# Two-layer gated attention trunk with RMSNorm, rotary embedding and final norm

A Trainium2 kernel in Tile, and a series of changes to it. Each change is traced through the code, then its result is given.

The kernel keeps the residual stream `h` transposed in SBUF and runs two layers of key/value, query and gate projections, softmax attention and output projection. `load` issues every weight chunk from the sync queue as four `wraw` tiles in one fixed order, and `split` turns a chunk into a rounded part `whi` (ScalarE) and a remainder `wlo` (VectorE), so that three matmuls per product recover most of fp32 precision. Chunk 0 is `wkva` and `w[i]` becomes chunk `i + 1`; `jkv`, `jq`, `jz` and `jo` name the chunk each part of a layer splits. Matmul and transpose results pass through the PSUM tags `mm`, `tr`, `sc` and `o`, and ScalarE and VectorE evacuate them. Tile orders the work by the reads and writes of its tiles, by slot release and, within a tag, by the order in which the code first writes the tiles, while `at(...)` sets only priorities.

## The inputs

The reference program's inputs, by name, type and shape:

~~~text
x: float32 [1, 256, 1024]
norm_g: float32 [2, 1024]
w_in_a: float32 [1, 1024, 2304]
sinks_a: float32 [1, 16]
w_in_b: float32 [1, 1024, 2560]
w_out: float32 [2, 1024, 1024]
final_g: float32 [1024]
~~~

## The kernel

This version passes the check below.

~~~python
from contextlib import ExitStack, contextmanager
import numpy as np
import concourse.bass as bass
import concourse.tile as tile
from concourse import mybir
from concourse._compat import with_exitstack
F32 = mybir.dt.float32
F32R = mybir.dt.float32r
AF = mybir.ActivationFunctionType
OP = mybir.AluOpType
S, D, H, HD, P = 256, 1024, 16, 64, 128
KT = D // P
T = S // P
TCX = dict(schedule_with_timeline_sim=True)
KS = 2
PRI = dict(skv=-8, kv=1, sq0=2, q0=5, sz0=8, z0=30, a00=20, a01=22, sq1=10, q1=40, a10=42, a11=44, sz1=41, z1=50,
           so0=48, o0=60, so1=61, o1=70)
EPS = 1e-5
NEG = -1e30
@with_exitstack
def trunk(ctx: ExitStack, tc: tile.TileContext, xT, gv, sinks, consts, wkva, w, outT):
    nc = tc.nc
    const = ctx.enter_context(tc.tile_pool(name="const", bufs=1))
    wp = ctx.enter_context(tc.tile_pool(name="wp", bufs=4))
    act = ctx.enter_context(tc.tile_pool(name="act", bufs=1))
    work = ctx.enter_context(tc.tile_pool(name="work", bufs=2))
    psum = ctx.enter_context(tc.tile_pool(name="psum", bufs=2, space=bass.MemoryType.PSUM))
    @contextmanager
    def at(p):
        old = tc.cur_priority
        tc.cur_priority = int(p * 1000)
        yield
        tc.cur_priority = old
    h = const.tile([P, KT, S], F32)
    g = const.tile([P, 3, KT], F32)
    nc.scalar.dma_start(g, gv)
    for i in range(4):
        nc.scalar.dma_start(h[:, 2 * i:2 * i + 2], xT[:, 2 * i:2 * i + 2])
    cst = const.tile([P, 896], F32)
    nsink = const.tile([P, H], F32)
    ident = cst[:, 0:128]
    cs = cst[:, 128:384].rearrange("p (c t d) -> p c t d", c=2, t=T)
    mask = {0: cst[:, 640:896], 1: cst[:, 384:640]}
    m0 = cst[:, 768:896]
    chunks = []
    def load(src):
        n = src.shape[-1]
        t = []
        for i in range(KT // KS):
            r = wp.tile([P, KS, n], F32, name="wraw", bufs=4)
            nc.sync.dma_start(r, src[:, KS * i:KS * i + KS])
            t.append(r)
        chunks.append(t)
    def split(j):
        hi, lo = [], []
        for r in chunks[j]:
            n = r.shape[-1]
            a = wp.tile([P, KS, n], F32R, name="whi", bufs=6)
            b = wp.tile([P, KS, n], F32R, name="wlo", bufs=6)
            nc.scalar.activation(a, r, AF.Copy)
            nc.vector.tensor_sub(b, r, a.bitcast(F32))
            for k in range(KS):
                hi.append(a[:, k])
                lo.append(b[:, k])
        return hi, lo
    load(wkva)
    nc.scalar.dma_start(cst, consts)
    nc.scalar.dma_start(nsink, sinks)
    for j in range(w.shape[0]):
        load(w[j])
    ones = const.tile([P, 2], F32)
    nc.vector.memset(ones, 1.0)
    mhalf = const.tile([P, T], F32)
    nc.vector.memset(mhalf, -0.5)
    sink = const.tile([P, H], F32)
    nc.vector.tensor_copy(sink, nsink)
    nc.vector.tensor_scalar(nsink, sink, -1.0, None, op0=OP.mult)
    acc = {}
    def split_h(layer, k):
        hi = act.tile([P, S], F32R, name=f"hh{k}")
        lo = act.tile([P, S], F32R, name=f"hl{k}")
        gc = g[:, layer, k:k + 1]
        nc.scalar.activation(hi, h[:, k], AF.Copy, scale=gc)
        nc.vector.scalar_tensor_tensor(lo, h[:, k], gc, hi.bitcast(F32), op0=OP.mult, op1=OP.subtract)
        return hi, lo
    def square(layer, k):
        q = work.tile([P, S], F32, name="sq", bufs=4)
        nc.scalar.activation(q, h[:, k], AF.Square)
        if k < 6 and k % 3:
            nc.gpsimd.tensor_add(acc[layer][-1], acc[layer][-1], q)
        else:
            acc.setdefault(layer, []).append(q)
    def stats(layer):
        a = acc[layer]
        ps = psum.tile([P, T, 2], F32, name="tr")
        for t in range(T):
            for i in range(len(a)):
                nc.tensor.matmul(ps[:, t], a[i][:, t * P:(t + 1) * P], ones, start=i == 0, stop=i == len(a) - 1)
        ms = work.tile([P, T], F32, name="ms")
        nc.vector.tensor_scalar(ms, ps[:, :, 0], 1.0 / D, EPS, op0=OP.mult, op1=OP.add)
        r = work.tile([P, T], F32, name="rstd")
        nc.gpsimd.tensor_tensor(r, ms, mhalf, op=OP.pow)
        pr = psum.tile([P, S], F32, name="tr")
        for t in range(T):
            nc.tensor.matmul(pr[:, t * P:(t + 1) * P], r[:, t:t + 1].to_broadcast([P, P]), ident,
                             start=True, stop=True)
        return r, pr
    hs = [split_h(0, k) for k in range(KT)]
    for k in range(KT):
        square(0, k)
    for layer in range(2):
        nkv = 2 if layer == 0 else 4
        per = H // nkv
        if layer == 0:
            jq, jz, jo = [1, 3], [2, 4], [5, 6]
            jkv = 0
        else:
            jkv, jq, jz, jo = 7, [8, 10], [9, 11], [12, 13]
        def proj(hw, t, n):
            hi, lo = hw
            ps = psum.tile([P, n], F32, name="mm", bufs=3)
            for k in range(KT):
                xh = hs[k][0][:, t * P:(t + 1) * P]
                xl = hs[k][1][:, t * P:(t + 1) * P]
                nc.tensor.matmul(ps, xh, hi[k], start=k == 0, stop=False)
                nc.tensor.matmul(ps, xh, lo[k], start=False, stop=False)
                nc.tensor.matmul(ps, xl, hi[k], start=False, stop=k == KT - 1)
            return ps
        with at(100 * layer + PRI["skv"]):
            hw = split(jkv)
        tc.cur_priority = int(1000 * (100 * layer + PRI["kv"]))
        pkv = [proj(hw, t, 2 * nkv * HD) for t in range(T)]
        rstd, pr = stats(layer)
        rh = work.tile([P, S], F32, name="rh")
        nc.vector.tensor_scalar(rh, pr, 0.5, None, op0=OP.mult)
        csr = work.tile([P, 2, T, HD], F32, name="csr")
        for t in range(T):
            nc.vector.tensor_scalar(csr[:, :, t], cs[:, :, t], rstd[:, t:t + 1], None, op0=OP.mult)
        def rope(ps, t, n):
            pv = ps.rearrange("p (n d) -> p n d", d=HD)
            t1 = work.tile([P, n, HD], F32, name="t1")
            t2 = work.tile([P, n, HD], F32, name="t2")
            nc.vector.tensor_mul(t1, pv, csr[:, 0, t, None, :].to_broadcast([P, n, HD]))
            nc.vector.tensor_mul(t2, pv, csr[:, 1, t, None, :].to_broadcast([P, n, HD]))
            nc.vector.tensor_sub(t1[:, :, :32], t1[:, :, :32], t2[:, :, 32:])
            nc.vector.tensor_add(t1[:, :, 32:], t1[:, :, 32:], t2[:, :, :32])
            return t1
        vs = act.tile([P, T, nkv, HD], F32, name="vs")
        ks = act.tile([P, nkv, 2, S], F32R, name="ks")
        for t in range(T):
            ps = pkv[t]
            nc.scalar.activation(vs[:, t], ps[:, nkv * HD:].rearrange("p (n d) -> p n d", d=HD), AF.Copy,
                                 scale=rstd[:, t:t + 1])
            kr = rope(ps[:, :nkv * HD], t, nkv)
            kst = work.tile([P, nkv, 3, HD], F32R, name="kst")
            nc.scalar.activation(kst[:, :, 0], kr, AF.Copy)
            nc.vector.tensor_sub(kst[:, :, 1], kr, kst[:, :, 0].bitcast(F32))
            nc.gpsimd.tensor_copy(kst[:, :, 2], kst[:, :, 0].bitcast(F32))
            for n0 in range(0, nkv, 2):
                pt = psum.tile([P, 4, P], F32, name="tr")
                for n in range(2):
                    for f in range(2):
                        nc.tensor.transpose(pt[:, 2 * n + f],
                                            kst[:, n0 + n, f:f + 2].rearrange("p a d -> p (a d)").bitcast(F32), ident)
                nc.scalar.activation(ks[:, n0:n0 + 2, :, t * P:(t + 1) * P],
                                     pt.rearrange("p (n f) s -> p n f s", n=2), AF.Copy)
        gt = [(act.tile([P, S], F32R, name=f"gh{k}"), act.tile([P, S], F32R, name=f"gl{k}")) for k in range(KT)]
        sz = act.tile([P, KT, S], F32, name="sz")
        def q_part(c):
            with at(B + PRI["sq%d" % c]):
                hw = split(jq[c])
            qs = act.tile([P, 8, S], F32R, name="qs", bufs=2)
            for t in range(T):
                ps = proj(hw, t, 512)
                q = rope(ps, t, 8)
                qst = work.tile([P, 8, 2, HD], F32R, name="qst")
                nc.scalar.activation(qst[:, :, 0], q, AF.Copy)
                nc.gpsimd.tensor_sub(qst[:, :, 1], q, qst[:, :, 0].bitcast(F32))
                for n0 in range(0, 8, 4):
                    pt = psum.tile([P, 4, P], F32, name="tr")
                    for n in range(4):
                        nc.tensor.transpose(pt[:, n],
                                            qst[:, n0 + n].rearrange("p a d -> p (a d)").bitcast(F32), ident)
                    nc.scalar.activation(qs[:, n0:n0 + 4, t * P:(t + 1) * P], pt, AF.Copy)
            return qs
        def attn(c, b, qs):
            nk = (b + 1) * P
            mx = work.tile([P, 8], F32, name="mx")
            nm = work.tile([P, 8], F32, name="nm")
            rs = work.tile([P, 8], F32, name="rs")
            pT = [work.tile([P, 8, P], F32, name=f"pT{kt}") for kt in range(b + 1)]
            es = work.tile([P, 8], F32, name="es")
            for q4 in range(2):
                sm = work.tile([P, 4, nk], F32, name="sm")
                hsl = slice(4 * q4, 4 * q4 + 4)
                for n0 in range(0, 4, 2):
                    sc = psum.tile([P, 2, S], F32, name="sc")
                    for n in range(2):
                        hd = 4 * q4 + n0 + n
                        kv = (8 * c + hd) // per
                        for f in range(2):
                            nc.tensor.matmul(sc[:, n], qs[:, hd, b * P:(b + 1) * P], ks[:, kv, f],
                                             start=f == 0, stop=f == 1)
                    for n in range(2):
                        hd = 4 * q4 + n0 + n
                        nc.vector.tensor_tensor_reduce(
                            out=sm[:, n0 + n], in0=sc[:, n, :nk], in1=m0 if b == 0 else mask[layer], scale=1.0,
                            scalar=-3e38, op0=OP.add, op1=OP.max, accum_out=mx[:, hd:hd + 1])
                if layer == 0:
                    ns = nsink[:, 8 * c + 4 * q4:8 * c + 4 * q4 + 4]
                    nc.vector.scalar_tensor_tensor(nm[:, hsl], mx[:, hsl], -0.125, ns, op0=OP.mult, op1=OP.min)
                    nc.vector.tensor_add(es[:, hsl], nm[:, hsl], sink[:, 8 * c + 4 * q4:8 * c + 4 * q4 + 4])
                    nc.scalar.activation(es[:, hsl], es[:, hsl], AF.Exp)
                else:
                    nc.vector.tensor_scalar(nm[:, hsl], mx[:, hsl], -0.125, None, op0=OP.mult)
                for n in range(4):
                    hd = 4 * q4 + n
                    nc.scalar.activation(sm[:, n], sm[:, n], AF.Exp, bias=nm[:, hd:hd + 1], scale=0.125,
                                         accum_out=rs[:, hd:hd + 1])
                if layer == 0:
                    nc.vector.tensor_add(rs[:, hsl], rs[:, hsl], es[:, hsl])
                ri = work.tile([P, 4], F32, name="ri")
                nc.vector.reciprocal(ri, rs[:, hsl])
                nc.gpsimd.tensor_mul(sm, sm, ri[:, :, None].to_broadcast([P, 4, nk]))
                for kt in range(b + 1):
                    pt = psum.tile([P, 4, P], F32, name="tr")
                    for n in range(4):
                        nc.tensor.transpose(pt[:, n], sm[:, n, kt * P:(kt + 1) * P], ident)
                    if kt == 0:
                        nc.scalar.activation(pT[kt][:, hsl], pt, AF.Copy)
                    else:
                        nc.vector.tensor_copy(pT[kt][:, hsl], pt)
            po = psum.tile([P, 4, P], F32, name="o", bufs=1)
            nv = 8 // per if per < 8 else 1
            for v in range(nv):
                kv = (8 * c) // per + v
                np_ = 4 // nv
                for par in range(2):
                    for kt in range(b + 1):
                        nc.tensor.matmul(po[64 * par:64 * par + 64, v * np_:(v + 1) * np_], vs[:, kt, kv],
                                         pT[kt][:, v * per + par:(v + 1) * per:2], start=kt == 0, stop=kt == b)
            return po
        def zproj(c):
            with at(B + PRI["sz%d" % c]):
                hi, lo = split(jz[c])
            with at(B + PRI["z%d" % c]):
                for f in range(4):
                    ps = psum.tile([P, S], F32, name="mm", bufs=3)
                    for k in range(KT):
                        wh = hi[k][:, f * P:(f + 1) * P]
                        wl = lo[k][:, f * P:(f + 1) * P]
                        nc.tensor.matmul(ps, wh, hs[k][0], start=k == 0, stop=False)
                        nc.tensor.matmul(ps, wh, hs[k][1], start=False, stop=False)
                        nc.tensor.matmul(ps, wl, hs[k][0], start=False, stop=k == KT - 1)
                    z = work.tile([P, S], F32, name="z")
                    th = work.tile([P, S], F32, name="th")
                    nc.vector.tensor_mul(z, ps, rh)
                    nc.scalar.activation(th, z, AF.Tanh)
                    nc.vector.scalar_tensor_tensor(sz[:, 4 * c + f], th, 1.0, z, op0=OP.add, op1=OP.mult)
        def gate(c, b, po):
            gf = work.tile([P, 4, P], F32, name="gf")
            sl = slice(b * P, (b + 1) * P)
            nc.vector.tensor_mul(gf, po, sz[:, 4 * c:4 * c + 4, sl])
            for f in range(4):
                gh, gl = gt[4 * c + f]
                nc.scalar.activation(gh[:, sl], gf[:, f], AF.Copy)
                nc.vector.tensor_sub(gl[:, sl], gf[:, f], gh[:, sl].bitcast(F32))
        B = 100 * layer
        def outp(c, last):
            with at(B + PRI["so%d" % c]):
                hi, lo = split(jo[c])
            with at(B + PRI["o%d" % c]):
                for dt in range(KT):
                    ps = psum.tile([P, S], F32, name="mm", bufs=3)
                    c0 = (dt % 4) * P
                    for k in range(4):
                        wh = hi[2 * k + dt // 4][:, c0:c0 + P]
                        wl = lo[2 * k + dt // 4][:, c0:c0 + P]
                        gh, gl = gt[4 * c + k]
                        nc.tensor.matmul(ps, wh, gh, start=k == 0, stop=False)
                        nc.tensor.matmul(ps, wh, gl, start=False, stop=False)
                        nc.tensor.matmul(ps, wl, gh, start=False, stop=k == 3)
                    nc.vector.tensor_add(h[:, dt], h[:, dt], ps)
                    if last:
                        if layer == 0:
                            nhs.append(split_h(1, dt))
                        square(layer + 1, dt)
        def attn_c(c, qs):
            for b in range(T):
                with at(B + PRI["a%d%d" % (c, b)]):
                    gate(c, b, attn(c, b, qs))
        nhs = []
        with at(B + PRI["q0"]):
            qs0 = q_part(0)
        zproj(0)
        attn_c(0, qs0)
        with at(B + PRI["q1"]):
            qs1 = q_part(1)
        zproj(1)
        attn_c(1, qs1)
        outp(0, False)
        outp(1, True)
        hs = nhs
    tc.cur_priority = 300000
    rstd, pr = stats(2)
    rb = work.tile([P, S], F32, name="rh")
    nc.vector.tensor_copy(rb, pr)
    for k in range(KT):
        o = act.tile([P, S], F32, name="of", tag=f"hh{k}")
        nc.vector.scalar_tensor_tensor(o, h[:, k], g[:, 2, k:k + 1], rb, op0=OP.mult, op1=OP.mult)
        nc.sync.dma_start(outT[:, k], o)
def _constants():
    pos = np.arange(S, dtype=np.float32)
    inv = (10000.0 ** (-np.arange(0, HD, 2) / HD)).astype(np.float32)
    ang = pos[:, None] * inv[None, :]
    c, s = np.cos(ang), np.sin(ang)
    tab = np.stack([np.concatenate([c, c], 1), np.concatenate([s, s], 1)])
    tab = tab.reshape(2, T, P, HD).transpose(2, 0, 1, 3).reshape(P, 2 * T * HD)
    i = np.arange(P)[:, None]
    j = np.arange(P)[None, :]
    low = np.where(j <= i, 0.0, NEG)
    upp = np.where(j > i, 0.0, NEG)
    return np.concatenate([np.eye(P), tab, np.zeros((P, P)), low, upp, low], 1).astype(np.float32)
def kernel(x, norm_g, w_in_a, sinks_a, w_in_b, w_out, final_g):
    import concourse.bacc as bacc
    from concourse.bass_utils import run_bass_kernel_spmd
    def pack(a):
        return a.reshape(KT, P, -1, 512).transpose(2, 1, 0, 3)
    def pack_out(a):
        return a.reshape(2, 4, P, 1024).transpose(0, 2, 1, 3).reshape(2, P, KT, 512)
    def heads(q, z):
        return np.stack([pack(q), pack(z)], 1).reshape(4, P, KT, 512)
    def feat(a):
        return a.reshape(-1, KT, P).transpose(2, 0, 1)
    x, norm_g, w_in_a, sinks_a, w_in_b, w_out, final_g = map(
        np.asarray, (x, norm_g, w_in_a, sinks_a, w_in_b, w_out, final_g))
    wa, wb = w_in_a[0], w_in_b[0]
    arrays = {
        "xT": x[0].T.reshape(KT, P, S).transpose(1, 0, 2),
        "gv": np.concatenate([feat(norm_g), feat(final_g)], 1),
        "sinks": np.broadcast_to(sinks_a, (P, H)),
        "consts": _constants(),
        "wkva": wa[:, 1024:1280].reshape(KT, P, 256).transpose(1, 0, 2),
        "w": np.concatenate([heads(wa[:, :1024], wa[:, 1280:]), pack_out(w_out[0]), pack(wb[:, 1024:1536]),
                             heads(wb[:, :1024], wb[:, 1536:]), pack_out(w_out[1])]),
    }
    arrays = {k: np.ascontiguousarray(v) for k, v in arrays.items()}
    nc = bacc.Bacc("TRN2", target_bir_lowering=False, num_devices=1)
    args = [nc.dram_tensor(k, v.shape, mybir.dt.from_np(v.dtype), kind="ExternalInput").ap()
            for k, v in arrays.items()]
    args.append(nc.dram_tensor("outT", (P, KT, S), F32, kind="ExternalOutput").ap())
    with tile.TileContext(nc, **TCX) as tc:
        trunk(tc, *args)
    r = run_bass_kernel_spmd(nc, [arrays], core_ids=[0])
    o = r.results[0]["outT"]
    return np.ascontiguousarray(o.transpose(1, 0, 2).reshape(D, S).T)[None]
~~~

## The check

Each version is built for the chip and then run in the instruction-level simulator with its race detector on. The run must end, and the outputs must be finite and agree with the reference within bounds. A version can fail by a data race (a PSUM bank conflict among them), a semaphore race, a deadlock, NaN or inf, wrong values, a read of memory that it has not written, or a refusal by the build. The simulator fills memory that was never written with NaN and refuses most reads of bytes that still belong to an earlier tile. Tile gives a tile its slot at its first write; tiles of one tag take their slots in the order in which the code first writes them, while other ready work may be reordered; a deadlock over slots is found when the kernel is built.

## Change 1, to the kernel above

~~~diff
--- before.py
+++ after.py
@@ -11,7 +11,6 @@
 S, D, H, HD, P = 256, 1024, 16, 64, 128
 KT = D // P
 T = S // P
-TCX = dict(schedule_with_timeline_sim=True)
 KS = 2
 PRI = dict(skv=-8, kv=1, sq0=2, q0=5, sz0=8, z0=30, a00=20, a01=22, sq1=10, q1=40, a10=42, a11=44, sz1=41, z1=50,
            so0=48, o0=60, so1=61, o1=70)
@@ -92,7 +91,7 @@
             acc.setdefault(layer, []).append(q)
     def stats(layer):
         a = acc[layer]
-        ps = psum.tile([P, T, 2], F32, name="tr")
+        ps = psum.tile([P, T, 2], F32, name="mm", bufs=3)
         for t in range(T):
             for i in range(len(a)):
                 nc.tensor.matmul(ps[:, t], a[i][:, t * P:(t + 1) * P], ones, start=i == 0, stop=i == len(a) - 1)
@@ -100,7 +99,7 @@
         nc.vector.tensor_scalar(ms, ps[:, :, 0], 1.0 / D, EPS, op0=OP.mult, op1=OP.add)
         r = work.tile([P, T], F32, name="rstd")
         nc.gpsimd.tensor_tensor(r, ms, mhalf, op=OP.pow)
-        pr = psum.tile([P, S], F32, name="tr")
+        pr = psum.tile([P, S], F32, name="mm", bufs=3)
         for t in range(T):
             nc.tensor.matmul(pr[:, t * P:(t + 1) * P], r[:, t:t + 1].to_broadcast([P, P]), ident,
                              start=True, stop=True)
@@ -349,7 +348,7 @@
     args = [nc.dram_tensor(k, v.shape, mybir.dt.from_np(v.dtype), kind="ExternalInput").ap()
             for k, v in arrays.items()]
     args.append(nc.dram_tensor("outT", (P, KT, S), F32, kind="ExternalOutput").ap())
-    with tile.TileContext(nc, **TCX) as tc:
+    with tile.TileContext(nc) as tc:
         trunk(tc, *args)
     r = run_bass_kernel_spmd(nc, [arrays], core_ids=[0])
     o = r.results[0]["outT"]
~~~

The change builds `TileContext` without `schedule_with_timeline_sim=True` and moves the two PSUM tiles of `stats`, `ps` and `pr`, from the `tr` tag to the `mm` tag with `bufs=3`. Two things are to be checked: whether `pr` can get an `mm` slot while both `pkv` tiles await `rstd`, and whether all PSUM tags together, with `mm` tiles of up to 512 columns, fit the eight banks.

In each layer the `mm` tiles are first written in code order: `pkv[0]`, `pkv[1]`, `ps`, `pr`. Earlier `mm` tiles from `outp` are freed by `nc.vector.tensor_add(h[:, dt], h[:, dt], ps)`. The `pkv` tiles stay live until the copy into `vs` and `rope` have read them, and both readers need `rstd`. The matmuls into `ps` read only `acc[layer]` and `ones`, and its one reader is the `tensor_scalar` that writes `ms`. That read frees the third slot, `pow` makes `r` from `ms` in SBUF, and `pr` enters the slot. `r` is the `rstd` that releases both `pkv` tiles, so no wait leads back to `pr`.

The largest tiles are `[P, 512]` for `mm`, `[P, 4, P]` for `tr` and `o`, and `[P, 2, S]` for `sc`. Each is 512 fp32 columns, or 2,048 bytes, one bank. The slots come to 3 + 2 + 2 + 1 = 8, the bank count on the Trainium skill's page "PSUM — Partial Sum Buffer". `TCX` goes together with its only use, and the data dependencies stay the same.

Verdict: it passes the check.

Result: the version passed the check.

## Change 2, to the kernel above

~~~diff
--- before.py
+++ after.py
@@ -11,7 +11,6 @@
 S, D, H, HD, P = 256, 1024, 16, 64, 128
 KT = D // P
 T = S // P
-TCX = dict(schedule_with_timeline_sim=True)
 KS = 2
 PRI = dict(skv=-8, kv=1, sq0=2, q0=5, sz0=8, z0=30, a00=20, a01=22, sq1=10, q1=40, a10=42, a11=44, sz1=41, z1=50,
            so0=48, o0=60, so1=61, o1=70)
@@ -326,10 +325,6 @@
     from concourse.bass_utils import run_bass_kernel_spmd
     def pack(a):
         return a.reshape(KT, P, -1, 512).transpose(2, 1, 0, 3)
-    def pack_out(a):
-        return a.reshape(2, 4, P, 1024).transpose(0, 2, 1, 3).reshape(2, P, KT, 512)
-    def heads(q, z):
-        return np.stack([pack(q), pack(z)], 1).reshape(4, P, KT, 512)
     def feat(a):
         return a.reshape(-1, KT, P).transpose(2, 0, 1)
     x, norm_g, w_in_a, sinks_a, w_in_b, w_out, final_g = map(
@@ -341,15 +336,15 @@
         "sinks": np.broadcast_to(sinks_a, (P, H)),
         "consts": _constants(),
         "wkva": wa[:, 1024:1280].reshape(KT, P, 256).transpose(1, 0, 2),
-        "w": np.concatenate([heads(wa[:, :1024], wa[:, 1280:]), pack_out(w_out[0]), pack(wb[:, 1024:1536]),
-                             heads(wb[:, :1024], wb[:, 1536:]), pack_out(w_out[1])]),
+        "w": np.concatenate([pack(wa[:, :1024]), pack(wa[:, 1280:]), pack(w_out[0]), pack(wb[:, 1024:1536]),
+                             pack(wb[:, :1024]), pack(wb[:, 1536:]), pack(w_out[1])]),
     }
     arrays = {k: np.ascontiguousarray(v) for k, v in arrays.items()}
     nc = bacc.Bacc("TRN2", target_bir_lowering=False, num_devices=1)
     args = [nc.dram_tensor(k, v.shape, mybir.dt.from_np(v.dtype), kind="ExternalInput").ap()
             for k, v in arrays.items()]
     args.append(nc.dram_tensor("outT", (P, KT, S), F32, kind="ExternalOutput").ap())
-    with tile.TileContext(nc, **TCX) as tc:
+    with tile.TileContext(nc) as tc:
         trunk(tc, *args)
     r = run_bass_kernel_spmd(nc, [arrays], core_ids=[0])
     o = r.results[0]["outT"]
~~~

The change builds `TileContext` without `schedule_with_timeline_sim=True`, removes `heads` and `pack_out`, and fills `w` by `pack` alone. Two things are to be checked: whether each chunk that `jq` and `jz` name holds the q or z columns its reader expects, and whether the `w_out` chunks hold the rows and columns that `outp` reads as `hi[2 * k + dt // 4]`.

`w[i]` becomes chunk `i + 1`, and `pack` of a 1024-column matrix gives two chunks, each with 512 columns and all eight row blocks. Chunks 1 and 2 now hold the two q halves, chunks 3 and 4 the two z halves. `jq, jz, jo = [1, 3], [2, 4], [5, 6]` stays, so `q_part(1)` splits chunk 3 and uses z columns 0–511 as the queries of heads 8–15. `zproj(0)` splits chunk 2 and fills `sz[:, 0:4]` from q columns 512–1023. Layer 1 exchanges chunks 9 and 10 in the same way.

`outp(c)` multiplies `hi[2 * k + dt // 4]` by `gt[4 * c + k]`, so that index must hold row block `4 * c + k` and column half `dt // 4`. `pack` puts row block j of column half c at index j. For c = 0, k = 1, dt = 0, index 2 holds rows 256–383 where rows 128–255 are due.

There are still 13 chunks of one shape, split in load order, so the kernel builds and runs to the end. Both faults put wrong numbers into `h` from layer 0 on.

Verdict: it gives wrong values.

Result: the version gave wrong values.

~~~text
output 0 (1, 256, 1024): relative error 1.406e+00 (under 2e-2 is asked for); farthest at (0, 119, 850): -8.779406547546387 for 8.632453918457031
~~~

## Change 3, on top of change 1

~~~diff
--- before.py
+++ after.py
@@ -104,17 +104,15 @@
             nc.tensor.matmul(pr[:, t * P:(t + 1) * P], r[:, t:t + 1].to_broadcast([P, P]), ident,
                              start=True, stop=True)
         return r, pr
-    hs = [split_h(0, k) for k in range(KT)]
-    for k in range(KT):
-        square(0, k)
+    hs = [(split_h(0, k), square(0, k))[0] for k in range(KT)]
     for layer in range(2):
         nkv = 2 if layer == 0 else 4
         per = H // nkv
         if layer == 0:
-            jq, jz, jo = [1, 3], [2, 4], [5, 6]
+            jq, jz, jo = [1, 2], [3, 4], [5, 6]
             jkv = 0
         else:
-            jkv, jq, jz, jo = 7, [8, 10], [9, 11], [12, 13]
+            jkv, jq, jz, jo = 7, [8, 9], [10, 11], [12, 13]
         def proj(hw, t, n):
             hi, lo = hw
             ps = psum.tile([P, n], F32, name="mm", bufs=3)
~~~

The change calls `square(0, k)` right after each `split_h(0, k)` and renumbers `jq` and `jz` in both layers so that q chunks are consecutive and z chunks follow. Two things are to be checked: whether each renumbered index names the chunk of `w` its reader expects, and whether the `split` calls release `wraw` slots in an order that lets every `load` proceed.

`heads` still stacks q and z alternately, so chunks 1 to 4 hold q0, z0, q1, z1. `jq, jz, jo = [1, 2], [3, 4], [5, 6]` makes `q_part(1)` name z0 and `zproj(0)` name q1. That would give wrong values, but only in a kernel that runs. The build meets the slots first.

`load` writes `KT // KS` = 4 `wraw` tiles per chunk into four slots, in chunk order, so one chunk fills the tag. The `split` calls come in the order 0, 1, 3, 2, 4: `q_part(0)`, `zproj(0)`, then `q_part(1)`. Once chunk 1 is split, chunk 2 holds all four slots, and the first load of chunk 3 waits for one. Only `split(2)` reads chunk 2, and its `whi` tiles are first written after those of `split(3)`, which come earlier in the code. `split(3)` needs chunk 3. The circle is closed.

`sz[:, 0:4]` is therefore never written, so `gate(0, 0, po)` cannot read its `po`. That tile keeps the single `o` slot, and the `po` matmul of `attn(0, 1, qs)` waits as well.

Verdict: it deadlocks.

Result: the version deadlocked.

~~~text
DeadlockException: Deadlock detected!
Tile wraw_105 (needed by I-106, InstDMACopy from kernel.py::50) is waiting for a slot of tag 'wraw' (without tag= or offset=, a tile's tag is its name) of pool 'wp' (bufs=4); all of that tag's slots are held by wraw_101, wraw_103, wraw_97, wraw_99.
Tile o_801 (needed by I-802, InstMatmult from kernel.py::237) is waiting for a slot of tag 'o' (without tag= or offset=, a tile's tag is its name) of pool 'psum' (bufs=1); all of that tag's slots are held by o_706.
If the tiles on a line above must be live at the same time, raise bufs= for their tag or give some of them another tag.
  line 349, in kernel: with tile.TileContext(nc) as tc:
~~~

## Change 4, to the kernel above

~~~diff
--- before.py
+++ after.py
@@ -100,14 +100,12 @@
         nc.vector.tensor_scalar(ms, ps[:, :, 0], 1.0 / D, EPS, op0=OP.mult, op1=OP.add)
         r = work.tile([P, T], F32, name="rstd")
         nc.gpsimd.tensor_tensor(r, ms, mhalf, op=OP.pow)
-        pr = psum.tile([P, S], F32, name="tr")
+        pr = psum.tile([P, S], F32, name="mm", bufs=3)
         for t in range(T):
             nc.tensor.matmul(pr[:, t * P:(t + 1) * P], r[:, t:t + 1].to_broadcast([P, P]), ident,
                              start=True, stop=True)
         return r, pr
-    hs = [split_h(0, k) for k in range(KT)]
-    for k in range(KT):
-        square(0, k)
+    hs = [(split_h(0, k), square(0, k))[0] for k in range(KT)]
     for layer in range(2):
         nkv = 2 if layer == 0 else 4
         per = H // nkv
~~~

The change moves `pr` in `stats` from the `tr` tag to the `mm` tag with `bufs=3` and calls `square(0, k)` right after each `split_h(0, k)`. Two things are to be checked: whether `pr` can get an `mm` slot while both `pkv` tiles are live, and whether `hs` and `acc[0]` keep the same contents with the four `sq` slots sufficing.

`pkv[0]` and `pkv[1]` are the first two `mm` tiles of a layer, and `pr` is the third in a tag of three slots. The `outp` tiles before them are freed by `nc.vector.tensor_add(h[:, dt], h[:, dt], ps)`. The matmuls of `pr` need `r`, which comes from `ps` in the `tr` tag through `ms`, and none of these reads a `pkv` tile. `r` is also the `rstd` that the readers of `pkv` await. So `pr` is written beside both live tiles, `rh` reads it, and the slots pass on to `q_part(0)`. The tag sizes stay 3 + 2 + 2 + 1 = 8 banks.

`(split_h(0, k), square(0, k))[0]` evaluates both calls and keeps the `(hi, lo)` pair, so `hs` has its eight pairs in k order. `square` still runs for k = 0 to 7: `acc[0]` keeps tiles 0, 3, 6 and 7, and tiles 1, 2, 4 and 5 are added in by `nc.gpsimd.tensor_add`. Tiles 4 and 5 take the slots of 1 and 2 after those additions, and 6 and 7 follow them. At most four `sq` tiles are live, and no addition waits for `stats`.

Verdict: it passes the check.

Result: the version passed the check.

## Change 5, on top of change 1

~~~diff
--- before.py
+++ after.py
@@ -111,10 +111,10 @@
         nkv = 2 if layer == 0 else 4
         per = H // nkv
         if layer == 0:
-            jq, jz, jo = [1, 3], [2, 4], [5, 6]
+            jq, jz, jo = [1, 2], [3, 4], [5, 6]
             jkv = 0
         else:
-            jkv, jq, jz, jo = 7, [8, 10], [9, 11], [12, 13]
+            jkv, jq, jz, jo = 7, [8, 9], [10, 11], [12, 13]
         def proj(hw, t, n):
             hi, lo = hw
             ps = psum.tile([P, n], F32, name="mm", bufs=3)
@@ -340,8 +340,8 @@
         "sinks": np.broadcast_to(sinks_a, (P, H)),
         "consts": _constants(),
         "wkva": wa[:, 1024:1280].reshape(KT, P, 256).transpose(1, 0, 2),
-        "w": np.concatenate([heads(wa[:, :1024], wa[:, 1280:]), pack_out(w_out[0]), pack(wb[:, 1024:1536]),
-                             heads(wb[:, :1024], wb[:, 1536:]), pack_out(w_out[1])]),
+        "w": np.concatenate([pack(wa[:, :1024]), pack(wa[:, 1280:]), pack_out(w_out[0]), pack(wb[:, 1024:1536]),
+                             pack(wb[:, :1024]), pack(wb[:, 1536:]), pack_out(w_out[1])]),
     }
     arrays = {k: np.ascontiguousarray(v) for k, v in arrays.items()}
     nc = bacc.Bacc("TRN2", target_bir_lowering=False, num_devices=1)
~~~

The change packs `w` with both q chunks before both z chunks in each layer and renumbers `jq` and `jz` to match that layout. Two things are to be checked: whether every index in `jq` and `jz` names the chunk its reader expects, and whether the order of `split` calls lets the `wraw`, `whi` and `wlo` slots be released in the order the loads need.

The packing now gives chunks 1 and 2 = q0, q1 and chunks 3 and 4 = z0, z1. `jq, jz, jo = [1, 2], [3, 4], [5, 6]` names exactly these, and `[8, 9], [10, 11]` does so in layer 1 after the kv chunk 7. Every reader would find its own columns.

`load` takes four `wraw` tiles per chunk from four slots, in chunk order 0, 1, 2, 3. The code calls `q_part(0)`, `zproj(0)`, `q_part(1)`, `zproj(1)`, so the chunks are split in the order 1, 3, 2, 4. After `split(1)` has read chunk 1, chunk 2 fills all four slots and chunk 3's first load must wait. Chunk 2 is read only by `split(2)`. The tags `whi` and `wlo` have six slots each, but their tiles are first written in code order, so those of `split(2)` follow those of `split(3)`. `split(3)` reads chunk 3, whose load waits for chunk 2's slots, and nothing in this circle can move.

Downstream, `zproj(0)` never fills `sz[:, 0:4]`. `gate` cannot read the first `po`, and the second `po` waits for the only `o` slot.

Verdict: it deadlocks.

Result: the version deadlocked.

~~~text
DeadlockException: Deadlock detected!
Tile wraw_105 (needed by I-106, InstDMACopy from kernel.py::50) is waiting for a slot of tag 'wraw' (without tag= or offset=, a tile's tag is its name) of pool 'wp' (bufs=4); all of that tag's slots are held by wraw_101, wraw_103, wraw_97, wraw_99.
Tile o_801 (needed by I-802, InstMatmult from kernel.py::239) is waiting for a slot of tag 'o' (without tag= or offset=, a tile's tag is its name) of pool 'psum' (bufs=1); all of that tag's slots are held by o_706.
If the tiles on a line above must be live at the same time, raise bufs= for their tag or give some of them another tag.
  line 351, in kernel: with tile.TileContext(nc) as tc:
~~~

## Change 6, to the kernel above

~~~diff
--- before.py
+++ after.py
@@ -112,10 +112,10 @@
         nkv = 2 if layer == 0 else 4
         per = H // nkv
         if layer == 0:
-            jq, jz, jo = [1, 3], [2, 4], [5, 6]
+            jq, jz, jo = [1, 2], [3, 4], [5, 6]
             jkv = 0
         else:
-            jkv, jq, jz, jo = 7, [8, 10], [9, 11], [12, 13]
+            jkv, jq, jz, jo = 7, [8, 9], [10, 11], [12, 13]
         def proj(hw, t, n):
             hi, lo = hw
             ps = psum.tile([P, n], F32, name="mm", bufs=3)
~~~

The change renumbers `jq` and `jz` in both layers so that q takes two consecutive chunks and z the next two, and leaves the packing of `w` as it is. Two things are to be checked: whether the order of `split` calls lets `wraw` slots free for the loads in their written order, and whether each index names the chunk that `heads` placed there.

Each chunk is four `wraw` tiles, `KT // KS` = 4, and the tag has four slots, so chunk 3 can load only as chunk 2 is released. The loads follow the chunk numbers. The splits follow the code: `q_part(0)` takes chunk 1, `zproj(0)` takes `jz[0]` = 3, and `q_part(1)` takes `jq[1]` = 2. When chunk 1 has been split, chunk 2 occupies all four slots. Its only reader is `split(2)`, whose `nc.scalar.activation(a, r, AF.Copy)` first writes `whi` tiles that come after those of `split(3)` in that tag's order. `split(3)` needs chunk 3, chunk 3 needs chunk 2's slots, and chunk 2 needs `split(2)`: a closed circle.

Without `split(3)` there is no `sz[:, 0:4]`, so `gate` cannot consume the `po` of `attn(0, 0, qs)`. With `bufs=1` on `o`, the `po` of `attn(0, 1, qs)` also waits.

The indices hold a second fault. `heads` lays out q0, z0, q1, z1 in chunks 1 to 4, so `q_part(1)` would read z0 and `zproj(0)` would read q1. The build meets the circle before any value is computed.

Verdict: it deadlocks.

Result: the version deadlocked.

~~~text
DeadlockException: Deadlock detected!
Tile wraw_105 (needed by I-106, InstDMACopy from kernel.py::51) is waiting for a slot of tag 'wraw' (without tag= or offset=, a tile's tag is its name) of pool 'wp' (bufs=4); all of that tag's slots are held by wraw_101, wraw_103, wraw_97, wraw_99.
Tile o_801 (needed by I-802, InstMatmult from kernel.py::240) is waiting for a slot of tag 'o' (without tag= or offset=, a tile's tag is its name) of pool 'psum' (bufs=1); all of that tag's slots are held by o_706.
If the tiles on a line above must be live at the same time, raise bufs= for their tag or give some of them another tag.
  line 352, in kernel: with tile.TileContext(nc, **TCX) as tc:
~~~

## Change 7, on top of change 1

~~~diff
--- before.py
+++ after.py
@@ -327,8 +327,6 @@
         return a.reshape(KT, P, -1, 512).transpose(2, 1, 0, 3)
     def pack_out(a):
         return a.reshape(2, 4, P, 1024).transpose(0, 2, 1, 3).reshape(2, P, KT, 512)
-    def heads(q, z):
-        return np.stack([pack(q), pack(z)], 1).reshape(4, P, KT, 512)
     def feat(a):
         return a.reshape(-1, KT, P).transpose(2, 0, 1)
     x, norm_g, w_in_a, sinks_a, w_in_b, w_out, final_g = map(
@@ -340,8 +338,8 @@
         "sinks": np.broadcast_to(sinks_a, (P, H)),
         "consts": _constants(),
         "wkva": wa[:, 1024:1280].reshape(KT, P, 256).transpose(1, 0, 2),
-        "w": np.concatenate([heads(wa[:, :1024], wa[:, 1280:]), pack_out(w_out[0]), pack(wb[:, 1024:1536]),
-                             heads(wb[:, :1024], wb[:, 1536:]), pack_out(w_out[1])]),
+        "w": np.concatenate([pack(wa[:, :1024]), pack(wa[:, 1280:]), pack_out(w_out[0]), pack(wb[:, 1024:1536]),
+                             pack(wb[:, :1024]), pack(wb[:, 1536:]), pack_out(w_out[1])]),
     }
     arrays = {k: np.ascontiguousarray(v) for k, v in arrays.items()}
     nc = bacc.Bacc("TRN2", target_bir_lowering=False, num_devices=1)
~~~

The change removes `heads` and packs `w` with both q chunks before both z chunks in each layer, leaving `jq`, `jz` and `jo` as they are. Two things are to be checked: whether the chunks that `q_part` and `zproj` split hold q and z columns respectively, and whether `jkv` and `jo` still name the layer-1 kv chunk and the `pack_out` chunks.

`w[i]` becomes chunk `i + 1`. `pack(wa[:, :1024])` now fills chunks 1 and 2 with q columns 0–511 and 512–1023, and `pack(wa[:, 1280:])` fills chunks 3 and 4 with the z halves. The kernel still has `jq, jz, jo = [1, 3], [2, 4], [5, 6]`. `q_part(0)` and `zproj(1)` find their own columns in chunks 1 and 4. `q_part(1)` splits chunk 3, so the queries of heads 8–15 are made from z columns 0–511 and then roped. `zproj(0)` splits chunk 2, so `sz[:, 0:4]`, the gate of features 0–511, is made from q columns 512–1023. In layer 1 `jq` and `jz` are `[8, 10], [9, 11]` over chunks q0, q1, z0, z1, which exchanges chunks 9 and 10.

The two q and two z chunks still total four, so `jkv` = 7 names the layer-1 kv chunk, and `jo` names the `pack_out` chunks 5, 6 and 12, 13.

Chunk shapes and the order of loads and splits are those of the version it starts from, so slots and dependencies hold and the kernel ends. Half the queries and half the gates in each layer use the wrong weights, and the output is wrong.

Verdict: it gives wrong values.

Result: the version gave wrong values.

~~~text
output 0 (1, 256, 1024): relative error 1.353e+00 (under 2e-2 is asked for); farthest at (0, 190, 514): -9.103036880493164 for 7.767635345458984
~~~
